# A change to a kernel

A Trainium2 kernel in Tile. Each change is traced through the code before it is run; then its result is given, and at the end why.

## The inputs

From the reference program:

~~~python
D_MODEL = 4096
BATCH = 1
SEQ = 256
DEPTH = 1
MIX_WIDTH = D_MODEL
NSA_WIDTH = D_MODEL // 2
GM_WIDTH = D_MODEL // 4
MEM_WIDTH = D_MODEL // 4
DH = 128
N_HEADS_NSA = NSA_WIDTH // DH
HEADS_PER_GROUP = 4
N_KV = N_HEADS_NSA // HEADS_PER_GROUP
KV_WIDTH = N_KV * DH
N_BRANCH = 3
CMP_LEN = 32
CMP_STRIDE = 16
SLC_BLOCK = 64
SLC_RATIO = SLC_BLOCK // CMP_STRIDE
TOP_N = 16
WINDOW = 512
Q_BLOCK = 128
CHUNK = 128
GM_GROUPS = 4
GM_DG = GM_WIDTH // GM_GROUPS
MEM_LEN = 256
MEM_HEADS = 4
MEM_DH = MEM_WIDTH // MEM_HEADS
LN_EPS = 1e-5
SPLIT_SIZES = (NSA_WIDTH,
               KV_WIDTH, KV_WIDTH,
               KV_WIDTH, KV_WIDTH,
               KV_WIDTH, KV_WIDTH,
               N_HEADS_NSA * N_BRANCH,
               NSA_WIDTH,
               GM_WIDTH, GM_WIDTH, GM_WIDTH,
               MEM_WIDTH, MEM_WIDTH)
IN_WIDTH = 2 * NSA_WIDTH + 6 * KV_WIDTH + N_HEADS_NSA * N_BRANCH + 3 * GM_WIDTH + 2 * MEM_WIDTH
_first_inputs = setup_inputs
~~~

The reference program's inputs, by name, type and shape:

~~~text
x: float32 [1, 256, 4096]
mem: float32 [1, 256, 4096]
w_in: float32 [4096, 12336]
w_cmp_k1: float32 [4096, 128]
w_cmp_k2: float32 [128, 128]
w_cmp_v1: float32 [4096, 128]
w_cmp_v2: float32 [128, 128]
pe_cmp_k: float32 [32, 128]
pe_cmp_v: float32 [32, 128]
gm_ln_g: float32 [1024]
gm_ln_b: float32 [1024]
w_spatial: float32 [4, 128, 128]
b_spatial: float32 [4, 128]
w_mem_kv: float32 [4096, 2048]
w_out: float32 [4096, 4096]
ln_g: float32 [4096]
ln_b: float32 [4096]
~~~

## The kernel

This version passes the check below.

~~~python
import heapq
from contextlib import ExitStack
import concourse.bass as bass
import concourse.tile as tile
from concourse import mybir
from concourse.masks import make_identity
from concourse._compat import with_exitstack
F32 = mybir.dt.float32
F32R = mybir.dt.float32r
AF = mybir.ActivationFunctionType
OP = mybir.AluOpType
AX = mybir.AxisListType
P = 128
D_MODEL = 4096
SEQ = 256
NT = SEQ // P
KT = D_MODEL // P
DH = 128
HEADS = 16
HG = 4
KV = 4
N_CMP = 15
CMP_STRIDE = 16
CMP_LEN = 32
GM_GROUPS = 4
LN_EPS = 1e-5
ZD = 5
W1, W2 = 4, 4
ALPHA = 2.0 ** 0.25
SCALE = DH ** -0.5
MSCALE = 256 ** -0.5
FAR = 1e30
GELU_C = 0.7978845608028654
GELU_A = 0.044715
O_Q, O_KC, O_VC, O_KS, O_VS, O_KW, O_VW, O_GATE = 0, 2048, 2560, 3072, 3584, 4096, 4608, 5120
O_ZN, O_U, O_V, O_ZG, O_QM, O_ZM = 5168, 7216, 8240, 9264, 10288, 11312
def slope(h):
    return 2.0 ** (-8.0 * (h + 1) / HEADS)
def bcast_rows(ap, n):
    return bass.AP(tensor=ap.tensor, offset=ap.offset, ap=[[0, P], [1, n]])
@with_exitstack
def decoder_layer(ctx: ExitStack, tc: tile.TileContext, x, mem, w_in, w_cmp_k1, w_cmp_k2, w_cmp_v1,
                  w_cmp_v2, pe_cmp_k, pe_cmp_v, gm_ln_g, gm_ln_b, w_spatial, b_spatial, w_mem_kv,
                  w_out, ln_g, ln_b, out):
    nc = tc.nc
    x2, mem2, out2 = x[0], mem[0], out[0]
    const = ctx.enter_context(tc.tile_pool(name="const", bufs=1))
    pages = ctx.enter_context(tc.tile_pool(name="pages", bufs=18))
    wp = ctx.enter_context(tc.tile_pool(name="wp", bufs=3))
    work = ctx.enter_context(tc.tile_pool(name="work", bufs=2))
    psum = ctx.enter_context(tc.tile_pool(name="psum", bufs=4, space=bass.MemoryType.PSUM))
    ctx.enter_context(tc.manual_schedule())
    def page(dtype, name):
        return pages.tile([P, 2048], dtype, name=name, tag="pg")
    def side_bank(name):
        return psum.tile([P, 512], F32, name=name, tag="sd", bufs=3)
    queue, seq, now = [], [0], [0]
    def later(fn, delay=1, cost=0.0):
        seq[0] += 1
        heapq.heappush(queue, (now[0] + delay, seq[0], cost, fn))
    def chain(items):
        items = [it if len(it) == 3 else (1,) + it for it in items]
        def go(i):
            items[i][2]()
            if i + 1 < len(items):
                later(lambda: go(i + 1), *items[i + 1][:2])
        later(lambda: go(0), *items[0][:2])
    BUDGET = 1.1
    def run_side():
        spent, kept = 0.0, []
        while queue and queue[0][0] <= now[0]:
            ready, s, cost, fn = heapq.heappop(queue)
            if cost and spent and spent + cost > BUDGET:
                kept.append((ready, s, cost, fn))
                continue
            spent += cost
            fn()
        for k in kept:
            heapq.heappush(queue, k)
    zeros = const.tile([P, 32], F32, name="zeros")
    nc.vector.memset(zeros, 0.0)
    def warm_up(n):
        ps = side_bank("ps_warm")
        for _ in range(n):
            nc.tensor.matmul(ps[:32, :P], zeros, zeros[:, 0:1].to_broadcast([P, P]), start=True, stop=True)
    ident = const.tile([P, P], F32, name="ident")
    make_identity(nc, ident)
    eps = const.tile([P, 1], F32, name="eps")
    nc.gpsimd.memset(eps, LN_EPS)
    dist = const.tile([P, SEQ], F32, name="dist")
    nc.gpsimd.iota(dist, pattern=[[-1, SEQ]], base=P, channel_multiplier=1,
                   allow_small_or_imprecise_dtypes=True)
    nc.gpsimd.affine_select(dist, dist, pattern=[[-1, SEQ]], base=P, channel_multiplier=1,
                            compare_op=OP.is_ge, fill=FAR)
    distc = const.tile([P, NT, N_CMP], F32, name="distc")
    nc.gpsimd.iota(distc, pattern=[[P, NT], [-CMP_STRIDE, N_CMP]], base=1 - CMP_LEN,
                   channel_multiplier=1, allow_small_or_imprecise_dtypes=True)
    nc.gpsimd.affine_select(distc, distc, pattern=[[P, NT], [-CMP_STRIDE, N_CMP]], base=1 - CMP_LEN,
                            channel_multiplier=1, compare_op=OP.is_ge, fill=FAR)
    maskc = const.tile([P, NT, N_CMP], F32, name="maskc")
    nc.gpsimd.memset(maskc, 1.0)
    nc.gpsimd.affine_select(maskc, maskc, pattern=[[P, NT], [-CMP_STRIDE, N_CMP]], base=1 - CMP_LEN,
                            channel_multiplier=1, compare_op=OP.is_ge, fill=0.0)
    alibic = const.tile([P, NT, HEADS, N_CMP], F32, name="alibic")
    def build_alibic():
        for h in range(HEADS):
            nc.vector.tensor_scalar_mul(alibic[:, :, h, :], distc, -slope(h))
    fst = const.tile([P, NT, 8, 6], F32, name="fst")
    lnc = const.tile([P, NT, 35], F32R, name="lnc")
    mv = const.tile([P, NT, 5], F32, name="mv")
    nc.gpsimd.memset(lnc.bitcast(F32), 0.0)
    nc.gpsimd.memset(lnc[:, :, 2:35:32].bitcast(F32), 1.0)
    gates = const.tile([P, NT, HEADS * 3], F32, name="gates")
    kcT = const.tile([P, KV, N_CMP], F32, name="kcT")
    vcn = const.tile([N_CMP, 2, KV * DH], F32R, name="vcn")
    wsT = const.tile([P, GM_GROUPS, P], F32, name="wsT")
    bT = const.tile([P, GM_GROUPS], F32, name="bT")
    fold = const.tile([P, 2, KV * N_CMP], F32, name="fold")
    idv = ident.rearrange("p (s g c) -> p s g c", s=2, g=KV)
    for a in range(2):
        nc.vector.tensor_tensor(fold[:, a].rearrange("p (g j) -> p g j", g=KV), idv[:, 0, :, a:a + N_CMP],
                                idv[:, 1, :, a:a + N_CMP], op=OP.add)
    peT = const.tile([P, 2, CMP_LEN], F32, name="peT")
    w2 = const.tile([P, 2, DH], F32, name="w2")
    def load_small():
        pe = work.tile([P, 2, 512], F32, name="pe", tag="nat")
        ws = work.tile([P, 2, 512], F32, name="ws", tag="nat")
        wsv = ws[:, 0, :].rearrange("p (g s) -> p g s", g=GM_GROUPS)
        for k, (dst, src) in enumerate((
                (w2[:, 0, :], w_cmp_k2), (w2[:, 1, :], w_cmp_v2), (pe[:CMP_LEN, 0, :DH], pe_cmp_k),
                (pe[:CMP_LEN, 1, :DH], pe_cmp_v), (pe[:GM_GROUPS, 0, DH:2 * DH], b_spatial),
                (wsv, w_spatial.rearrange("g t s -> t g s")))):
            later(lambda dst=dst, src=src: nc.sync.dma_start(dst, src), k + 1)
        later(lambda: nc.gpsimd.affine_select(wsv, wsv, pattern=[[0, GM_GROUPS], [-1, P]], base=0,
                                              channel_multiplier=1, compare_op=OP.is_ge, fill=0.0), 8)
        def t1():
            ps = side_bank("ps_small")
            nc.tensor.transpose(ps[:, 0:CMP_LEN], pe[:CMP_LEN, 0, :DH], ident[:CMP_LEN, :CMP_LEN])
            nc.tensor.transpose(ps[:, 32:32 + CMP_LEN], pe[:CMP_LEN, 1, :DH], ident[:CMP_LEN, :CMP_LEN])
            nc.tensor.transpose(ps[:, 64:64 + GM_GROUPS], pe[:GM_GROUPS, 0, DH:2 * DH],
                                ident[:GM_GROUPS, :GM_GROUPS])
            later(lambda: (nc.vector.tensor_copy(peT.rearrange("p a l -> p (a l)"), ps[:, 0:64]),
                           nc.vector.tensor_copy(bT, ps[:, 64:64 + GM_GROUPS])))
        def t2():
            ps = side_bank("ps_ws")
            for g in range(GM_GROUPS):
                nc.tensor.transpose(ps[:, g * P:(g + 1) * P], wsv[:, g, :], ident)
            later(lambda: nc.scalar.activation(wsT.rearrange("p g t -> p (g t)"), ps, AF.Copy))
        later(t1, 9, 0.3)
        later(t2, 11, 0.5)
    def split_from(src, hi, lo):
        nc.scalar.activation(hi, src, AF.Copy)
        nc.vector.tensor_tensor(lo, src, hi.bitcast(F32), op=OP.subtract)
    def product3(out, w, m, start, stop):
        nc.tensor.matmul(out, w[0], m[1], start=start, stop=False)
        nc.tensor.matmul(out, w[1], m[0], start=False, stop=False)
        nc.tensor.matmul(out, w[0], m[0], start=False, stop=stop)
    def load_rows(src, kg, name):
        t = work.tile([P, NT, 512], F32, name=name, tag="nat")
        nc.sync.dma_start(t, src[:, kg * 512:(kg + 1) * 512].rearrange("(t p) d -> p t d", p=P))
        return t
    def transposed_group(nat, pg, name, steps_between, halves=(0, 1)):
        pv = pg.rearrange("p (b s t) -> p b s t", b=4, s=2)
        def half(i):
            ps = side_bank(name)
            for b in range(2):
                for t in range(NT):
                    c = (2 * i + b) * P
                    nc.tensor.transpose(ps[:, b * SEQ + t * P:b * SEQ + (t + 1) * P],
                                        nat[:, t, c:c + P], ident)
            pb = ps.rearrange("p (b t) -> p b t", b=2)
            def evac():
                split_from(pb, pv[:, 2 * i:2 * i + 2, 0, :], pv[:, 2 * i:2 * i + 2, 1, :])
            if steps_between:
                later(evac)
            else:
                evac()
        if steps_between:
            chain([(0.45, lambda: half(0)), (0.45, lambda: half(1))])
        else:
            for i in halves:
                half(i)
    class Chunk:
        def __init__(self, w, col, width, ops, order, done, name, sums=None, scale=1.0):
            self.w, self.col, self.width, self.ops = w, col, width, ops
            self.order, self.done, self.name = order, done, name
            self.sums, self.scale = sums, scale
            self.acc = []
    chunks = []
    memp = [None] * 8
    xp = [None] * 8
    yp = {}
    def x_op(kt, part, t, src):
        return src[kt // 4][:, ((kt % 4) * 2 + part) * SEQ + t * P:((kt % 4) * 2 + part) * SEQ + (t + 1) * P]
    natural = list(range(KT))
    def add(w, col, width, src, done, name, order=natural):
        chunks.append(Chunk(w, col, width, src, order, done, name))
    def add_T(w, col, src, sums, done, name, scale=1.0):
        chunks.append(Chunk(w, col, 512, src, natural, done, name, sums, scale))
    def sum_block(c, b):
        a, dst = c.acc[b], c.sums(b)
        t = work.tile([P, 512], F32, name="rest", tag="y")[:, :SEQ]
        nc.scalar.activation(t, a[:, SEQ:], AF.Copy, scale=c.scale)
        nc.vector.scalar_tensor_tensor(dst, a[:, :SEQ], c.scale, t, op0=OP.mult, op1=OP.add)
    def buffer_T(name):
        t = [None]
        def sums(b):
            if b == 0:
                t[0] = work.tile([P, 4, SEQ], F32, name=name, tag="nat")
            return t[0][:, b]
        return t, sums
    kmT = [None]
    vm = [None]
    def add_km(j):
        t, sums = buffer_T("km")
        def done(c):
            if j == 0:
                kmT[0] = [page(F32R, "kmT").rearrange("p (b t) -> p b t", b=8) for _ in range(2)]
            for i in range(2):
                b = slice(4 * j + 2 * i, 4 * j + 2 * i + 2)
                split_from(t[0][:, 2 * i:2 * i + 2], kmT[0][0][:, b], kmT[0][1][:, b])
        add_T(w_mem_kv, 512 * j, memp, sums, done, f"km{j}")
    def done_vm(j):
        def f(c):
            if j == 0:
                vm[0] = [page(F32R, "vm").rearrange("p (t n) -> p t n", t=NT) for _ in range(2)]
            for i in range(NT):
                n = slice(j * 512, (j + 1) * 512)
                split_from(c.acc[i], vm[0][0][:, i, n], vm[0][1][:, i, n])
        return f
    def add_z(col, dst, name):
        t, sums = buffer_T("z")
        def done(c):
            d = dst()
            def sig(b):
                nc.scalar.activation(d[:, b], t[0][:, b], AF.Sigmoid)
                later(lambda: nc.vector.tensor_tensor(d[:, b], t[0][:, b], d[:, b], op=OP.mult))
            later(lambda: sig(slice(0, 2)), ZD)
            later(lambda: sig(slice(2, 4)), ZD + 1)
        add_T(w_in, col, xp, sums, done, name)
    zmT, qmT = [None] * 2, [None] * 2
    def add_zm(j):
        def dst():
            if j == 0:
                zmT[0] = page(F32, "zmT").rearrange("p (j b t) -> p j b t", j=2, b=4)
            return zmT[0][:, j]
        add_z(O_ZM + 512 * j, dst, f"zm{j}")
    def y_page(first, name):
        pg = page(F32R, name)
        yp[first // 4] = pg
        return pg.rearrange("p (b s t) -> p b s t", b=4, s=2)
    def gated(ps, z, dst, lo_dst, name):
        y = work.tile([P, 512], F32, name=name, tag="y")
        nc.vector.tensor_tensor(y.rearrange("p (b t) -> p b t", b=z.shape[1]), ps, z, op=OP.mult)
        yv = y.rearrange("p (b t) -> p b t", b=z.shape[1])
        later(lambda: split_from(yv, dst, lo_dst))
    def add_qm(j):
        t, sums = buffer_T("qm")
        def done(c):
            qmT[j] = page(F32R, "qmT").rearrange("p (b s t) -> p b s t", b=4, s=2)
            for i in range(2):
                b = slice(2 * i, 2 * i + 2)
                split_from(t[0][:, b], qmT[j][:, b, 0], qmT[j][:, b, 1])
            later(lambda: mem_attention(j), 1)
        add_T(w_in, O_QM + 512 * j, xp, sums, done, f"qm{j}", MSCALE)
    def mem_attention(j):
        yv = y_page(24 + 4 * j, f"y_mem{j}")
        prob, pT, ops = {}, {}, []
        def scores(t):
            ps = side_bank("ps_ms")
            for hh in range(2):
                for b in range(2):
                    blk = 2 * hh + b
                    product3(ps[:, hh * SEQ:(hh + 1) * SEQ],
                             [qmT[j][:, blk, s, t * P:(t + 1) * P] for s in range(2)],
                             [kmT[0][s][:, 4 * j + blk, :] for s in range(2)], b == 0, b == 1)
            def soft():
                nm = work.tile([P, 8], F32, name="nm", tag="st", bufs=6)
                nc.vector.tensor_reduce(nm[:, 0:2], ps.rearrange("p (h m) -> p h m", h=2), axis=AX.X,
                                        op=OP.max, negate=True)
                pr = work.tile([P, 512], F32, name="pm", tag="sm", bufs=5)
                prob[t] = pr
                def exps():
                    for hh in range(2):
                        nc.scalar.activation(pr[:, hh * SEQ:(hh + 1) * SEQ], ps[:, hh * SEQ:(hh + 1) * SEQ], AF.Exp,
                                             bias=nm[:, hh:hh + 1], accum_out=nm[:, 2 + hh:3 + hh])
                def norm():
                    nc.vector.reciprocal(nm[:, 4:6], nm[:, 2:4])
                    for hh in range(2):
                        nc.vector.tensor_scalar_mul(pr[:, hh * SEQ:(hh + 1) * SEQ],
                                                    pr[:, hh * SEQ:(hh + 1) * SEQ], nm[:, 4 + hh:5 + hh])
                later(exps)
                later(norm, 2)
            later(soft)
        def trans(hh):
            ps = side_bank("ps_mt")
            for m in range(2):
                for t in range(NT):
                    nc.tensor.transpose(ps[:, m * SEQ + t * P:m * SEQ + (t + 1) * P],
                                        prob[t][:, hh * SEQ + m * P:hh * SEQ + (m + 1) * P], ident)
            pt = work.tile([P, 2, 512], F32R, name="pTm", tag="pT", bufs=2)
            pT[hh] = pt
            later(lambda: split_from(ps, pt[:, 0], pt[:, 1]))
        def pv(hh):
            ps = side_bank("ps_mo")
            for b in range(2):
                for m in range(2):
                    n = ((2 * j + hh) * 2 + b) * P
                    product3(ps[:, b * SEQ:(b + 1) * SEQ], [vm[0][s][:, m, n:n + P] for s in range(2)],
                             [pT[hh][:, s, m * SEQ:(m + 1) * SEQ] for s in range(2)], m == 0, m == 1)
            later(lambda: gated(ps.rearrange("p (b t) -> p b t", b=2), zmT[0][:, j, 2 * hh:2 * hh + 2, :],
                                yv[:, 2 * hh:2 * hh + 2, 0, :], yv[:, 2 * hh:2 * hh + 2, 1, :], "ym"))
        chain([(1.3, lambda: scores(0)), (1.3, lambda: scores(1)), (4, 0.45, lambda: trans(0)),
               (0.45, lambda: trans(1)), (1.3, lambda: pv(0)), (1.3, lambda: pv(1))])
    def add_cmp(which):
        t, sums = buffer_T("c")
        def done(c):
            blk = []
            def half(a):
                pe = peT[:, which, a * CMP_STRIDE:(a + 1) * CMP_STRIDE]
                u = work.tile([P, 4, SEQ], F32, name="cpe", tag="nat") if a == 0 else t[0]
                blk.append(page(F32R, f"blk{which}").rearrange("p (s n) -> p s n", s=2))
                nc.vector.tensor_tensor(u.rearrange("p g (j l) -> p (g j) l", l=CMP_STRIDE),
                                        t[0].rearrange("p g (j l) -> p (g j) l", l=CMP_STRIDE),
                                        pe[:, None, :].to_broadcast([P, 64, CMP_STRIDE]), op=OP.add)
                uv = u.rearrange("p g t -> p (g t)")
                later(lambda: split_from(uv, blk[a][:, 0], blk[a][:, 1]))
            half(0)
            later(lambda: half(1))
            later(lambda: compress(which, blk), 2)
        add_T(w_in, (O_KC, O_VC)[which], xp, sums, done, ("kc", "vc")[which])
    def compress(which, blk):
        w1d = (w_cmp_k1, w_cmp_v1)[which]
        acc, w1, w1s, osb = [None], {}, {}, [None]
        def load(i):
            w1[i] = page(F32, "w1").rearrange("p (l h) -> p l h", h=P)
            nc.sync.dma_start(w1[i], w1d[i * 2048:(i + 1) * 2048, :].rearrange("(l p) h -> p l h", p=P))
        def parts(i, j):
            if j == 0:
                w1s[i] = page(F32R, "w1s").rearrange("p (l s h) -> p l s h", s=2, h=P)
            l = slice(4 * j, 4 * j + 4)
            k = slice((8 * i + 4 * j) % 16, (8 * i + 4 * j) % 16 + 4)
            split_from(w1[i // 2][:, k], w1s[i][:, l, 0], w1s[i][:, l, 1])
        def mm(i):
            if i == 0:
                acc[0] = side_bank("ps_h")
            for l in range(8 * i, 8 * i + 8):
                a, r = divmod(l, CMP_STRIDE)
                rows = blk[a].rearrange("p s (c l) -> p (s c) l", l=CMP_STRIDE)[:, :, r]
                nc.tensor.matmul(acc[0][:, a * 256:(a + 1) * 256], rows, w1s[i][:, l % 8].rearrange("p s h -> p (s h)"),
                                 start=(r == 0), stop=(r == CMP_STRIDE - 1))
        def out():
            osb[0] = work.tile([P, 512], F32, name="osb", tag="y")
            nc.scalar.activation(osb[0], acc[0], AF.Copy)
        def add():
            acc[0] = side_bank("ps_h2")
            for q in range(4):
                nc.tensor.matmul(acc[0][:, :n], osb[0][:, q * P:(q + 1) * P], fold[:, q // 2], start=(q == 0),
                                 stop=(q == 3))
        n = KV * N_CMP
        t = work.tile([P, 2, n], F32, name="gelu", tag="gelu", bufs=1)
        def gelu():
            nc.scalar.activation(t[:, 0, :], acc[0][:, :n], AF.Copy)
            nc.vector.tensor_tensor(t[:, 1, :], t[:, 0, :], t[:, 0, :], op=OP.mult)
            nc.vector.tensor_tensor(t[:, 1, :], t[:, 1, :], t[:, 0, :], op=OP.mult)
            nc.vector.scalar_tensor_tensor(t[:, 1, :], t[:, 1, :], GELU_A, t[:, 0, :], op0=OP.mult, op1=OP.add)
            nc.scalar.activation(t[:, 1, :], t[:, 1, :], AF.Tanh, scale=GELU_C)
        def gelu2():
            nc.vector.tensor_scalar(t[:, 1, :], t[:, 1, :], 1.0, 0.5, op0=OP.add, op1=OP.mult)
            nc.vector.tensor_tensor(t[:, 1, :], t[:, 1, :], t[:, 0, :], op=OP.mult)
        def second():
            ps = side_bank("ps_c2")
            if which == 0:
                nc.tensor.matmul(ps[:, :n], w2[:, 0, :], t[:, 1, :], start=True, stop=True)
                later(lambda: nc.vector.tensor_copy(kcT.rearrange("p g j -> p (g j)"), ps[:, :n]))
            else:
                for g in range(KV):
                    nc.tensor.matmul(ps[:N_CMP, g * DH:(g + 1) * DH], t[:, 1, g * N_CMP:(g + 1) * N_CMP],
                                     w2[:, 1, :], start=True, stop=True)
                later(lambda: split_from(ps[:N_CMP, :], vcn[:, 0], vcn[:, 1]))
        load(0)
        load(1)
        later(lambda: parts(0, 0), 1)
        later(lambda: parts(0, 1), 2)
        items = [(4, 0, lambda: None)]
        for i in range(4):
            if i < 3:
                items.append((0, 0, lambda i=i: parts(i + 1, 0)))
            items.append((0, 0.9, lambda i=i: mm(i)))
            if i < 3:
                items.append((1, 0, lambda i=i: parts(i + 1, 1)))
                items.append((1, 0, lambda: None))
        chain(items + [(0, out), (0.4, add), (0, gelu), (0, lambda: None), (0, gelu2), (0.4, second)])
    kswT, vsw = [None], [None]
    def add_k(br):
        def sums(b):
            if kswT[0] is None:
                kswT[0] = page(F32, "kswT").rearrange("p (g r t) -> p g r t", g=KV, r=2)
            return kswT[0][:, b, br, :]
        add_T(w_in, (O_KS, O_KW)[br], xp, sums, lambda c: None, ("ks", "kw")[br])
    def done_v(br, lo, hi, src=0):
        def f(c):
            if vsw[0] is None:
                vsw[0] = [page(F32R, "vsw").rearrange("p (r t n) -> p r t n", r=2, t=NT) for _ in range(2)]
            for i in range(NT):
                split_from(c.acc[i][:, src:src + hi - lo], vsw[0][0][:, br, i, lo:hi], vsw[0][1][:, br, i, lo:hi])
        return f
    def done_vg(c):
        done_v(1, 280, 512)(c)
        for i in range(NT):
            nc.vector.tensor_copy(gates[:, i, :], c.acc[i][:, 232:280])
        later(lambda: nc.scalar.activation(gates, gates, AF.Sigmoid), 2)
    zq = {}
    def add_zn(g):
        def dst():
            zq[g] = page(F32, f"zq{g}").rearrange("p (a h t) -> p a h t", a=2, h=HG)
            return zq[g][:, 0]
        add_z(O_ZN + 512 * g, dst, f"zn{g}")
    def add_q(g):
        add_T(w_in, O_Q + 512 * g, xp, lambda b: zq[g][:, 1, b], lambda c: nsa(g), f"q{g}", SCALE)
    def nsa(g):
        yv = y_page(4 * g, f"y_nsa{g}")
        zT, qT = zq[g][:, 0], zq[g][:, 1]
        a, b = (nsa_block(g, t, yv, zT, qT) for t in range(NT))
        items = [a["cmp"], b["cmp"]] + a["scores"] + b["scores"][:3] + a["norm"] + a["out"]
        items += b["scores"][3:] + b["norm"] + b["out"]
        chain(items)
    def nsa_block(g, t, yv, zT, qT):
        nk = (t + 1) * P
        d = dist[:, SEQ - nk:]
        hu = 2 - t
        s = work.tile([P, 64], F32, name="coef", tag="coef", bufs=4)
        pc = work.tile([P, HG, 16], F32, name="pc", tag="pc", bufs=4)
        pcv = pc[:, :, :N_CMP]
        probs, pT, o = {}, {}, [None]
        def cmp_scores():
            ps = side_bank("ps_sc")
            for h in range(HG):
                nc.tensor.matmul(ps[:, h * N_CMP:(h + 1) * N_CMP], qT[:, h, t * P:(t + 1) * P], kcT[:, g, :],
                                 start=True, stop=True)
            def soft():
                nc.vector.tensor_tensor(pcv, ps[:, :HG * N_CMP].rearrange("p (h j) -> p h j", h=HG),
                                        alibic[:, t, 4 * g:4 * g + 4, :], op=OP.add)
                nc.vector.tensor_reduce(s[:, 48:52], pcv, axis=AX.X, op=OP.max, negate=True)
                nc.vector.tensor_tensor(pcv, pcv, s[:, 48:52, None].to_broadcast([P, HG, N_CMP]), op=OP.add)
            def fin():
                nc.vector.tensor_tensor(pcv, pcv, maskc[:, t, None, :].to_broadcast([P, HG, N_CMP]), op=OP.mult)
                nc.vector.tensor_reduce(s[:, 0:12:3], pcv, axis=AX.X, op=OP.add)
            later(soft, 1)
            later(lambda: nc.scalar.activation(pcv, pcv, AF.Exp), 2)
            later(fin, 3)
        def scores(u):
            ps = side_bank("ps_s")
            p = work.tile([P, hu, 2, nk], F32, name="p", tag="sm", bufs=5)
            psv = ps.rearrange("p (h r k) -> p h r k", h=hu, r=2)
            for i in range(hu):
                h = hu * u + i
                probs[h] = p[:, i]
                nc.tensor.matmul(psv[:, i], qT[:, h, t * P:(t + 1) * P], kswT[0][:, g, :, :nk], start=True, stop=True)
            def soft():
                for i in range(hu):
                    nc.vector.scalar_tensor_tensor(p[:, i], d[:, None, :].to_broadcast([P, 2, nk]),
                                                   -slope(4 * g + hu * u + i), psv[:, i], op0=OP.mult, op1=OP.add)
                nc.vector.tensor_reduce(s[:, 24 + 2 * hu * u:24 + 2 * hu * (u + 1)],
                                        p.rearrange("p h r k -> p (h r) k"), axis=AX.X, op=OP.max, negate=True)
            def exps():
                for i in range(hu):
                    h = hu * u + i
                    for r in range(2):
                        nc.scalar.activation(p[:, i, r], p[:, i, r], AF.Exp,
                                             bias=s[:, 24 + 2 * h + r:25 + 2 * h + r],
                                             accum_out=s[:, 3 * h + 1 + r:3 * h + 2 + r])
            later(soft, 1)
            later(exps, 2)
        def coefs():
            nc.vector.tensor_scalar_max(s[:, 0:12], s[:, 0:12], 1e-30)
            nc.vector.reciprocal(s[:, 12:24], s[:, 0:12])
            nc.vector.tensor_tensor(s[:, 12:24], s[:, 12:24], gates[:, t, 12 * g:12 * g + 12], op=OP.mult)
            nc.vector.tensor_tensor(pcv, pcv, s[:, 12:24:3, None].to_broadcast([P, HG, N_CMP]), op=OP.mult)
        def weigh(h):
            for r in range(2):
                nc.vector.tensor_scalar_mul(probs[h][:, r], probs[h][:, r], s[:, 13 + 3 * h + r:14 + 3 * h + r])
        def trans(r, kb):
            ps = side_bank("ps_pt")
            n = P if r < 2 else N_CMP
            for h in range(HG):
                src = probs[h][:, r, kb * P:(kb + 1) * P] if r < 2 else pcv[:, h]
                nc.tensor.transpose(ps[:n, h * P:(h + 1) * P], src, ident)
            pt = work.tile([P, 2, 512], F32R, name="pT", tag="pT", bufs=2)
            pT[r, kb] = pt[:n]
            later(lambda: split_from(ps[:n], pt[:n, 0], pt[:n, 1]))
        terms = [(2, 0)] + [(r, kb) for kb in range(t + 1) for r in range(2)]
        def pv(i):
            r, kb = terms[i]
            if i == 0:
                o[0] = side_bank("ps_o")
            d = slice(g * DH, (g + 1) * DH)
            w = [vcn[:, s, d] if r == 2 else vsw[0][s][:, r, kb, d] for s in range(2)]
            product3(o[0], w, [pT[r, kb][:, s] for s in range(2)], i == 0, i == len(terms) - 1)
            if i == len(terms) - 1:
                later(lambda: gated(o[0].rearrange("p (b t) -> p b t", b=HG), zT[:, :, t * P:(t + 1) * P],
                                    yv[:, :, 0, t * P:(t + 1) * P], yv[:, :, 1, t * P:(t + 1) * P], "yn"))
        out = [(1, 0.45, lambda: trans(*terms[0])), (0, 0.45, lambda: trans(*terms[1]))]
        for i in range(len(terms)):
            out.append((1, 0.65, lambda i=i: pv(i)))
            if i + 2 < len(terms):
                out.append((0, 0.2, lambda i=i: trans(*terms[i + 2])))
        return {"cmp": (0, 0.2, cmp_scores),
                "scores": [(1, 0.86, lambda u=u: scores(u)) for u in range(HG // hu)],
                "norm": [(3, 0, coefs), (1, 0, lambda: (weigh(0), weigh(1))), (1, 0, lambda: (weigh(2), weigh(3)))],
                "out": out}
    vraw, svb, gmst = [None], [None], [None]
    def done_gv(j):
        def f(c):
            if j == 0:
                vraw[0] = page(F32, "vraw").rearrange("p (t n) -> p t n", t=NT)
                gmst[0] = const.tile([P, NT, 2, 6], F32, name="gmst")
            for i in range(NT):
                nc.scalar.activation(vraw[0][:, i, j * 512:(j + 1) * 512], c.acc[i], AF.Copy)
                nc.vector.bn_stats(gmst[0][:, i, j, :], c.acc[i])
            if j == 1:
                gm_norm()
        return f
    def gm_norm():
        gb = [work.tile([P, 2, 512], F32, name=n, tag="nat") for n in ("gmg", "gmb")]
        gv = [t.rearrange("p a n -> p (a n)") for t in gb]
        nc.sync.dma_start(gv[0], bcast_rows(gm_ln_g, 1024))
        nc.sync.dma_start(gv[1], bcast_rows(gm_ln_b, 1024))
        mv = const.tile([P, NT, 4], F32, name="gmmv")
        def stats():
            for i in range(NT):
                nc.vector.bn_aggr(mv[:, i, 0:2], gmst[0][:, i].rearrange("p a s -> p (a s)"))
                nc.scalar.activation(mv[:, i, 2:3], mv[:, i, 1:2], AF.Sqrt, bias=eps)
        def stats2():
            for i in range(NT):
                nc.vector.reciprocal(mv[:, i, 3:4], mv[:, i, 2:3])
        def norm(i):
            v = vraw[0][:, i, :]
            nc.vector.tensor_scalar(v, v, mv[:, i, 0:1], mv[:, i, 3:4], op0=OP.subtract, op1=OP.mult)
        def affine(i, k, op):
            v = vraw[0][:, i, :]
            nc.vector.tensor_tensor(v, v, gv[k], op=op)
        def spatial(i, gp):
            ps = side_bank("ps_sv")
            for g in range(2):
                n = (2 * gp + g) * 256
                nc.tensor.matmul(ps[:, g * 256:(g + 1) * 256], wsT[:, 2 * gp + g, :], vraw[0][:, i, n:n + 256],
                                 start=True, stop=True)
            def evac():
                if svb[0] is None:
                    svb[0] = page(F32, "svb").rearrange("p (t n) -> p t n", t=NT)
                for g in range(2):
                    n = (2 * gp + g) * 256
                    nc.vector.tensor_scalar_add(svb[0][:, i, n:n + 256], ps[:, g * 256:(g + 1) * 256],
                                                bT[:, 2 * gp + g:2 * gp + g + 1])
            later(evac)
        items = [(0, stats), (0, lambda: None), (0, stats2), (0, lambda: norm(0)), (0, lambda: norm(1))]
        items += [(0, lambda i=i, k=k, op=op: affine(i, k, op)) for i in range(NT)
                  for k, op in ((0, OP.mult), (1, OP.add))]
        items += [(0.9, lambda i=i, gp=gp: spatial(i, gp)) for gp in range(2) for i in range(NT)]
        chain(items)
    def done_zg(j):
        def f(c):
            z = work.tile([P, NT, 512], F32, name="zg", tag="nat")
            for i in range(NT):
                nc.scalar.activation(z[:, i, :], c.acc[i], AF.Sigmoid)
            def times():
                for i in range(NT):
                    nc.vector.tensor_tensor(z[:, i, :], c.acc[i], z[:, i, :], op=OP.mult)
            def gate():
                for i in range(NT):
                    n = svb[0][:, i, j * 512:(j + 1) * 512]
                    nc.vector.tensor_tensor(n, n, z[:, i, :], op=OP.mult)
            later(times, 1)
            later(gate, 2)
        return f
    def done_u(j):
        def f(c):
            nat = work.tile([P, NT, 512], F32, name="yg", tag="nat")
            for i in range(NT):
                nc.vector.tensor_tensor(nat[:, i, :], c.acc[i], svb[0][:, i, j * 512:(j + 1) * 512], op=OP.mult)
            yv = y_page(16 + 4 * j, f"y_gm{j}")
            def evac(i, ps):
                split_from(ps.rearrange("p (b t) -> p b t", b=2), yv[:, 2 * i:2 * i + 2, 0, :],
                           yv[:, 2 * i:2 * i + 2, 1, :])
            def half(i):
                ps = side_bank("ps_yg")
                for b in range(2):
                    for t in range(NT):
                        n = (2 * i + b) * P
                        nc.tensor.transpose(ps[:, b * SEQ + t * P:b * SEQ + (t + 1) * P], nat[:, t, n:n + P], ident)
                later(lambda: evac(i, ps))
            chain([(0.45, lambda: half(0)), (0.45, lambda: half(1))])
        return f
    res, gb = [None] * 4, [None] * 2
    xr, gr = {}, {}
    def res_of(i, n):
        return res[2 * i + n // 4][:, (n % 4) * 512:(n % 4 + 1) * 512]
    def before_out(n):
        xr[n] = load_rows(x2, n, "xr")
        gr[n] = work.tile([P, NT, 512], F32, name="gr", tag="nat")[:, 0, :]
        nc.sync.dma_start(gr[n], bcast_rows(ln_g[n * 512:(n + 1) * 512], 512))
    def load_gb(s):
        t = page(F32, "gbraw")
        gb[s] = page(F32R, "gb")
        nc.gpsimd.memset(t[0:35], 0.0)
        for p0 in (0, 32):
            for r, n, v in ((0, 2, ln_g), (2, 1, ln_b)):
                v = v[s * 2048:(s + 1) * 2048]
                nc.sync.dma_start(t[p0 + r:p0 + r + n], bass.AP(tensor=v.tensor, offset=v.offset,
                                                                ap=[[0, n], [1, 2048]]))
        def parts(q):
            c = slice(q * 512, (q + 1) * 512)
            nc.scalar.activation(gb[s][0:35, c], t[0:35, c], AF.Copy)
            nc.vector.tensor_tensor(gb[s][32:35, c], t[32:35, c], gb[s][32:35, c].bitcast(F32), op=OP.subtract)
        for q in range(4):
            later(lambda q=q: parts(q), 4 + 2 * q)
    def residual(n, i, acc):
        if n % 4 == 0:
            res[2 * i + n // 4] = page(F32, f"res{i}_{n}")
        r = res_of(i, n)
        nc.vector.scalar_tensor_tensor(r, xr[n][:, i, :], ALPHA, acc, op0=OP.mult, op1=OP.add)
        nc.vector.bn_stats(fst[:, i, n, :], r)
    def times_g(n, i):
        r = res_of(i, n)
        nc.vector.tensor_tensor(r, r, gr[n], op=OP.mult)
    def done_out(n):
        def f(c):
            residual(n, 0, c.acc[0])
            later(lambda: residual(n, 1, c.acc[1]), 1)
            later(lambda: times_g(n, 0), 2)
            later(lambda: times_g(n, 1), 3)
        return f
    lnr = [None] * NT
    def ln_coefs(i, meanwhile):
        nc.vector.bn_aggr(mv[:, i, 0:2], fst[:, i].rearrange("p a s -> p (a s)"))
        nc.scalar.activation(mv[:, i, 2:3], mv[:, i, 1:2], AF.Sqrt, bias=eps)
        meanwhile()
        nc.vector.reciprocal(mv[:, i, 3:4], mv[:, i, 2:3])
        nc.vector.scalar_tensor_tensor(mv[:, i, 4:5], mv[:, i, 0:1], -1.0, mv[:, i, 3:4], op0=OP.mult, op1=OP.mult)
        nmr = mv[:, i, 4:5].to_broadcast([P, 2])
        nc.vector.tensor_copy(lnc[:, i, 0:33:32], nmr)
        nc.vector.tensor_tensor(lnc[:, i, 1:34:32], nmr, lnc[:, i, 0:33:32].bitcast(F32), op=OP.subtract)
    def ln_rows(i):
        ps = side_bank("ps_lnc")
        nc.tensor.transpose(ps[:35, :P], lnc[:, i, :].bitcast(F32), ident)
        lnr[i] = work.tile([35, P], F32R, name="lnr", tag="lnr", bufs=2)
        nc.scalar.activation(lnr[i], ps[:35, :P], AF.Copy)
    def ln_piece(i, n):
        ps = side_bank("ps_ln")
        c = slice((n % 4) * 512, (n % 4 + 1) * 512)
        nc.tensor.matmul(ps, lnr[i], gb[n // 4][0:35, c], start=True, stop=True)
        def out():
            r = res_of(i, n)
            nc.vector.scalar_tensor_tensor(r, r, mv[:, i, 3:4], ps, op0=OP.mult, op1=OP.add)
            nc.sync.dma_start(out2[i * P:(i + 1) * P, n * 512:(n + 1) * 512], r)
        return out
    for j in range(2):
        add_km(j)
    for j in range(2):
        add(w_mem_kv, 1024 + 512 * j, 512, memp, done_vm(j), f"vm{j}")
    for j in range(2):
        add_zm(j)
    for j in range(2):
        add_qm(j)
    add_cmp(0)
    add_cmp(1)
    add_k(0)
    add(w_in, O_VS, 512, xp, done_v(0, 0, 512), "vs")
    add_k(1)
    add(w_in, O_VW, 280, xp, done_v(1, 0, 280), "vw")
    add(w_in, O_VW + 280, 280, xp, done_vg, "vg")
    for g in range(KV):
        add_zn(g)
        add_q(g)
    for j in range(2):
        add(w_in, O_V + 512 * j, 512, xp, done_gv(j), f"gv{j}")
    for j in range(2):
        add(w_in, O_ZG + 512 * j, 512, xp, done_zg(j), f"zg{j}")
    for j in range(2):
        add(w_in, O_U + 512 * j, 512, xp, done_u(j), f"u{j}")
    y_order = list(range(24, 32)) + list(range(0, 16)) + list(range(16, 24))
    for n in range(8):
        add(w_out, 512 * n, 512, yp, done_out(n), f"out{n}", y_order)
    KG = 2
    LEAD = 6
    NS = KT // KG
    steps = [(c, k) for c in chunks for k in range(0, KT, KG)]
    nsteps = len(steps)
    tail = nsteps - NS
    raw, parts = {}, {}
    def load(i, pieces=1):
        if i >= nsteps:
            return
        c, k = steps[i]
        t = wp.tile([P, KG, 512], F32, name="w", tag="w", bufs=4)
        r0 = c.order[k] * P
        src = c.w[r0:r0 + KG * P, c.col:c.col + c.width].rearrange("(k p) n -> p k n", p=P)
        for q in range(pieces):
            ks = slice(q * KG // pieces, (q + 1) * KG // pieces)
            nc.sync.dma_start(t[:, ks, :c.width], src[:, ks])
        raw[i] = t
    def split(i, j):
        if i >= nsteps:
            return
        c = steps[i][0]
        kind = "wppywpps"[(i - tail) % 8] if i >= tail else "w"
        if kind == "p":
            if j == 0:
                parts[i] = page(F32R, "wt").rearrange("p (j s n) -> p j s n", j=KG, s=2)
            hi, lo = parts[i][:, j, 0], parts[i][:, j, 1]
        elif kind == "y":
            t = work.tile([P, 2, 512], F32R, name="wt", tag="pT", bufs=2)
            hi, lo = t[:, 0], t[:, 1]
        elif kind == "s":
            hi, lo = (work.tile([P, 512], F32R, name="wt", tag="sm", bufs=5) for _ in range(2))
        else:
            hi = wp.tile([P, 512], F32R, name="wh", tag="wh", bufs=4)
            lo = wp.tile([P, 512], F32R, name="wl", tag="wl", bufs=4)
        split_from(raw[i][:, j, :c.width], hi[:, :c.width], lo[:, :c.width])
        parts[i, j] = hi, lo
    def new_acc(c):
        c.acc.append(psum.tile([P, 512], F32, name="acc", tag="acc", bufs=5))
    def products_T(i, half):
        c, k = steps[i]
        for b in (2 * half, 2 * half + 1):
            if k == 0:
                new_acc(c)
            for j in range(KG):
                kt = c.order[k + j]
                x = c.ops[kt // 4][:, (kt % 4) * 512:(kt % 4 + 1) * 512]
                hi, lo = (w[:, b * P:(b + 1) * P] for w in parts[i, j])
                if k + j < KT - 1:
                    nc.tensor.matmul(c.acc[b], hi, x, start=(k + j == 0), stop=False)
                nc.tensor.matmul(c.acc[b][:, :SEQ], lo, x[:, :SEQ], start=False, stop=False)
                if k + j == KT - 1:
                    nc.tensor.matmul(c.acc[b], hi, x, start=False, stop=True)
            if k == KT - KG:
                if b:
                    sum_block(c, b - 1)
                if b == 3:
                    later(lambda: sum_block(c, 3), 0)
    def products(i, j, tiles=range(NT)):
        c, k = steps[i]
        if c.sums:
            return products_T(i, j)
        hi, lo = parts[i, j]
        kt = c.order[k + j]
        first, last = k + j == 0, k + j == KT - 1
        for t in tiles:
            a = c.acc[t][:, :c.width]
            xh, xl = x_op(kt, 0, t, c.ops), x_op(kt, 1, t, c.ops)
            product3(a, (xh, xl), (hi[:, :c.width], lo[:, :c.width]), first, last)
    mnat = {}
    mnat[0] = work.tile([P, NT, 512], F32, name="mn", tag="nat")
    rows0 = mem2[:, 0:512].rearrange("(t p) d -> p t d", p=P)
    nc.sync.dma_start(mnat[0][:, :, 0:256], rows0[:, :, 0:256])
    load(0, 2)
    nc.sync.dma_start(mnat[0][:, :, 256:512], rows0[:, :, 256:512])
    load(1)
    mnat[1] = load_rows(mem2, 1, "mn")
    load(2)
    warm_up(W1)
    memp[0] = page(F32R, "mem0")
    transposed_group(mnat[0], memp[0], "ps_m", False, (0,))
    warm_up(W2)
    split(0, 0)
    split(0, 1)
    for i in range(tail):
        now[0] = i
        c, k = steps[i]
        if k == 0 and not c.sums:
            for _ in range(NT):
                new_acc(c)
        load(i + 3)
        if i < 16 and i % 2 == 0 and i // 2 + 2 < 8:
            mnat[i // 2 + 2] = load_rows(mem2, i // 2 + 2, "mn")
        if c.name.startswith("out") and k == 12:
            before_out(int(c.name[3:]))
        if c.name in ("out2", "out3") and k == 8:
            load_gb(int(c.name[3:]) - 2)
        split(i + 1, 0)
        if c.sums:
            split(i + 1, 1)
        products(i, 0)
        if not c.sums:
            split(i + 1, 1)
        products(i, 1)
        if i < 16 and i % 2 == 0 and i // 2 + 1 < 8:
            g = i // 2 + 1
            if g == 1:
                transposed_group(mnat[0], memp[0], "ps_m", False, (1,))
            memp[g] = page(F32R, f"mem{g}")
            transposed_group(mnat[g], memp[g], "ps_m", False)
        if i == 17:
            build_alibic()
            load_small()
        if c.name == "vm1" and k % 4 == 0:
            g = k // 4
            xp[g] = page(F32R, f"x{g}")
            nat = load_rows(x2, g, "xn")
            later(lambda nat=nat, g=g: transposed_group(nat, xp[g], "ps_x", True), 1)
        if k == KT - KG:
            later(lambda c=c: c.done(c), LEAD + 1 if c.name == "out6" else 1)
        run_side()
    c = chunks[-1]
    for _ in range(NT):
        new_acc(c)
    for k in range(NS + LEAD):
        i = tail + k
        now[0] = i
        load(i + 3)
        if k == LEAD + 5:
            before_out(7)
            nc.scalar.activation(mv[:, 0, 2:3], eps, AF.Sqrt)
        split(i + 1, 0)
        if k == NS + 2:
            ln_rows(0)
        if k < NS:
            products(i, 0, (0,))
        if k >= LEAD:
            products(i - LEAD, 0, (1,))
        split(i + 1, 1)
        if k < NS:
            products(i, 1, (0,))
        if k >= NS + 2:
            ln_piece(0, 2 * (k - NS - 2))()
        if k >= LEAD:
            products(i - LEAD, 1, (1,))
        if k == NS - 1:
            residual(7, 0, c.acc[0])
            ln_coefs(0, lambda: times_g(7, 0))
        if k >= NS + 2 and k < NS + LEAD - 1:
            ln_piece(0, 2 * (k - NS) - 3)()
        run_side()
    assert not queue, len(queue)
    ends = [ln_piece(0, n) for n in range(2 * LEAD - 5, 8)]
    residual(7, 1, c.acc[1])
    ln_coefs(1, lambda: times_g(7, 1))
    for f in ends:
        f()
    ln_rows(1)
    for n in range(8):
        ln_piece(1, n)()
_INS = ["x", "mem", "w_in", "w_cmp_k1", "w_cmp_k2", "w_cmp_v1", "w_cmp_v2", "pe_cmp_k", "pe_cmp_v",
        "gm_ln_g", "gm_ln_b", "w_spatial", "b_spatial", "w_mem_kv", "w_out", "ln_g", "ln_b"]
_OUTS = [((1, SEQ, D_MODEL), "float32")]
def kernel(**inputs):
    import numpy as _np
    import concourse.bacc as _bacc
    import concourse.tile as _tile
    from concourse import mybir as _mybir
    from concourse.bass_utils import run_bass_kernel_spmd as _run
    nc = _bacc.Bacc("TRN2", target_bir_lowering=False, num_devices=1, dynamic_dma_scratch_size=1024)
    arrays, args = {}, []
    for name in _INS:
        a = _np.ascontiguousarray(inputs[name])
        arrays[f"in_{name}_dram"] = a
        args.append(nc.dram_tensor(f"in_{name}_dram", a.shape, _mybir.dt.from_np(a.dtype), kind="ExternalInput").ap())
    for i, (shape, dtype) in enumerate(_OUTS):
        dt = _mybir.dt.from_np(_np.dtype(dtype))
        args.append(nc.dram_tensor(f"out_{i}_dram", shape, dt, kind="ExternalOutput").ap())
    with _tile.TileContext(nc) as tc:
        decoder_layer(tc, *args)
    r = _run(nc, [arrays], core_ids=[0])
    return r.results[0]["out_0_dram"]
~~~

## The check

Each version is built for the chip and then run in the instruction-level simulator with its race detector on. The run must end, and the outputs must be finite and agree with the reference within bounds. A version can fail by a data race, a semaphore race, a deadlock, NaN or inf, wrong values, a read of memory that it has not written, or a refusal by the build. The simulator fills memory that was never written with NaN and refuses most reads of bytes that still belong to an earlier tile. Tile gives a tile its slot at its first write; tiles of one tag take their slots in the order in which the code first writes them, while other ready work may be reordered; a deadlock over slots is found when the kernel is built.

## Change 1, to the kernel above

~~~diff
--- before.py
+++ after.py
@@ -101,17 +101,13 @@
     nc.gpsimd.memset(maskc, 1.0)
     nc.gpsimd.affine_select(maskc, maskc, pattern=[[P, NT], [-CMP_STRIDE, N_CMP]], base=1 - CMP_LEN,
                             channel_multiplier=1, compare_op=OP.is_ge, fill=0.0)
-    alibic = const.tile([P, NT, HEADS, N_CMP], F32, name="alibic")
-    def build_alibic():
-        for h in range(HEADS):
-            nc.vector.tensor_scalar_mul(alibic[:, :, h, :], distc, -slope(h))
     fst = const.tile([P, NT, 8, 6], F32, name="fst")
     lnc = const.tile([P, NT, 35], F32R, name="lnc")
     mv = const.tile([P, NT, 5], F32, name="mv")
     nc.gpsimd.memset(lnc.bitcast(F32), 0.0)
     nc.gpsimd.memset(lnc[:, :, 2:35:32].bitcast(F32), 1.0)
     gates = const.tile([P, NT, HEADS * 3], F32, name="gates")
-    kcT = const.tile([P, KV, N_CMP], F32, name="kcT")
+    kw3 = const.tile([P, SEQ], F32, name="kw3")
     vcn = const.tile([N_CMP, 2, KV * DH], F32R, name="vcn")
     wsT = const.tile([P, GM_GROUPS, P], F32, name="wsT")
     bT = const.tile([P, GM_GROUPS], F32, name="bT")
@@ -372,7 +368,7 @@
             ps = side_bank("ps_c2")
             if which == 0:
                 nc.tensor.matmul(ps[:, :n], w2[:, 0, :], t[:, 1, :], start=True, stop=True)
-                later(lambda: nc.vector.tensor_copy(kcT.rearrange("p g j -> p (g j)"), ps[:, :n]))
+                later(lambda: nc.vector.tensor_copy(keys_cs()[:, :, 1:16], ps[:, :n].rearrange("p (g j) -> p g j", g=KV)))
             else:
                 for g in range(KV):
                     nc.tensor.matmul(ps[:N_CMP, g * DH:(g + 1) * DH], t[:, 1, g * N_CMP:(g + 1) * N_CMP],
@@ -391,12 +387,19 @@
                 items.append((1, 0, lambda i=i: parts(i + 1, 1)))
                 items.append((1, 0, lambda: None))
         chain(items + [(0, out), (0.4, add), (0, gelu), (0, lambda: None), (0, gelu2), (0.4, second)])
-    kswT, vsw = [None], [None]
+    vsw, keys = [None], [None]
+    KC = 16 + SEQ
+    def keys_page():
+        if keys[0] is None:
+            keys[0] = page(F32, "keys")
+        return keys[0]
+    def keys_cs():
+        return keys_page()[:, :KV * KC].rearrange("p (g k) -> p g k", g=KV)
+    def keys_w(g):
+        return kw3 if g == 3 else keys_page()[:, KV * KC + g * SEQ:KV * KC + (g + 1) * SEQ]
     def add_k(br):
         def sums(b):
-            if kswT[0] is None:
-                kswT[0] = page(F32, "kswT").rearrange("p (g r t) -> p g r t", g=KV, r=2)
-            return kswT[0][:, b, br, :]
+            return keys_w(b) if br else keys_cs()[:, b, 16:KC]
         add_T(w_in, (O_KS, O_KW)[br], xp, sums, lambda c: None, ("ks", "kw")[br])
     def done_v(br, lo, hi, src=0):
         def f(c):
@@ -422,7 +425,7 @@
         yv = y_page(4 * g, f"y_nsa{g}")
         zT, qT = zq[g][:, 0], zq[g][:, 1]
         a, b = (nsa_block(g, t, yv, zT, qT) for t in range(NT))
-        items = [a["cmp"], b["cmp"]] + a["scores"] + b["scores"][:3] + a["norm"] + a["out"]
+        items = a["scores"] + b["scores"][:3] + a["norm"] + a["out"]
         items += b["scores"][3:] + b["norm"] + b["out"]
         chain(items)
     def nsa_block(g, t, yv, zT, qT):
@@ -433,36 +436,44 @@
         pc = work.tile([P, HG, 16], F32, name="pc", tag="pc", bufs=4)
         pcv = pc[:, :, :N_CMP]
         probs, pT, o = {}, {}, [None]
-        def cmp_scores():
-            ps = side_bank("ps_sc")
-            for h in range(HG):
-                nc.tensor.matmul(ps[:, h * N_CMP:(h + 1) * N_CMP], qT[:, h, t * P:(t + 1) * P], kcT[:, g, :],
-                                 start=True, stop=True)
-            def soft():
-                nc.vector.tensor_tensor(pcv, ps[:, :HG * N_CMP].rearrange("p (h j) -> p h j", h=HG),
-                                        alibic[:, t, 4 * g:4 * g + 4, :], op=OP.add)
-                nc.vector.tensor_reduce(s[:, 48:52], pcv, axis=AX.X, op=OP.max, negate=True)
-                nc.vector.tensor_tensor(pcv, pcv, s[:, 48:52, None].to_broadcast([P, HG, N_CMP]), op=OP.add)
+        def cmp_soft():
+            nc.vector.tensor_reduce(s[:, 48:52], pcv, axis=AX.X, op=OP.max, negate=True)
+            nc.vector.tensor_tensor(pcv, pcv, s[:, 48:52, None].to_broadcast([P, HG, N_CMP]), op=OP.add)
             def fin():
                 nc.vector.tensor_tensor(pcv, pcv, maskc[:, t, None, :].to_broadcast([P, HG, N_CMP]), op=OP.mult)
                 nc.vector.tensor_reduce(s[:, 0:12:3], pcv, axis=AX.X, op=OP.add)
-            later(soft, 1)
-            later(lambda: nc.scalar.activation(pcv, pcv, AF.Exp), 2)
-            later(fin, 3)
+            later(lambda: nc.scalar.activation(pcv, pcv, AF.Exp), 1)
+            later(fin, 2)
         def scores(u):
-            ps = side_bank("ps_s")
             p = work.tile([P, hu, 2, nk], F32, name="p", tag="sm", bufs=5)
-            psv = ps.rearrange("p (h r k) -> p h r k", h=hu, r=2)
+            k0 = N_CMP + nk
+            banks = []
             for i in range(hu):
                 h = hu * u + i
                 probs[h] = p[:, i]
-                nc.tensor.matmul(psv[:, i], qT[:, h, t * P:(t + 1) * P], kswT[0][:, g, :, :nk], start=True, stop=True)
+                ps = side_bank("ps_s")
+                pw = ps[:, k0:k0 + nk] if t == 0 else side_bank("ps_w")[:, :nk]
+                q = qT[:, h, t * P:(t + 1) * P]
+                nc.tensor.matmul(ps[:, :k0], q, keys_cs()[:, g, 1:16 + nk], start=True, stop=True)
+                nc.tensor.matmul(pw, q, keys_w(g)[:, :nk], start=True, stop=True)
+                banks.append((ps, pw))
             def soft():
                 for i in range(hu):
-                    nc.vector.scalar_tensor_tensor(p[:, i], d[:, None, :].to_broadcast([P, 2, nk]),
-                                                   -slope(4 * g + hu * u + i), psv[:, i], op0=OP.mult, op1=OP.add)
+                    h = hu * u + i
+                    ps, pw = banks[i]
+                    nc.vector.scalar_tensor_tensor(pcv[:, h], distc[:, t], -slope(4 * g + h), ps[:, :N_CMP],
+                                                   op0=OP.mult, op1=OP.add)
+                    if t == 0:
+                        nc.vector.scalar_tensor_tensor(p[:, i], d[:, None, :].to_broadcast([P, 2, nk]), -slope(4 * g + h),
+                                                       ps[:, N_CMP:k0 + nk].rearrange("p (r k) -> p r k", r=2),
+                                                       op0=OP.mult, op1=OP.add)
+                    else:
+                        for r, sc in enumerate((ps[:, N_CMP:k0], pw)):
+                            nc.vector.scalar_tensor_tensor(p[:, i, r], d, -slope(4 * g + h), sc, op0=OP.mult, op1=OP.add)
                 nc.vector.tensor_reduce(s[:, 24 + 2 * hu * u:24 + 2 * hu * (u + 1)],
                                         p.rearrange("p h r k -> p (h r) k"), axis=AX.X, op=OP.max, negate=True)
+                if u == HG // hu - 1:
+                    cmp_soft()
             def exps():
                 for i in range(hu):
                     h = hu * u + i
@@ -505,8 +516,7 @@
             out.append((1, 0.65, lambda i=i: pv(i)))
             if i + 2 < len(terms):
                 out.append((0, 0.2, lambda i=i: trans(*terms[i + 2])))
-        return {"cmp": (0, 0.2, cmp_scores),
-                "scores": [(1, 0.86, lambda u=u: scores(u)) for u in range(HG // hu)],
+        return {"scores": [(1, 0.9, lambda u=u: scores(u)) for u in range(HG // hu)],
                 "norm": [(3, 0, coefs), (1, 0, lambda: (weigh(0), weigh(1))), (1, 0, lambda: (weigh(2), weigh(3)))],
                 "out": out}
     vraw, svb, gmst = [None], [None], [None]
@@ -793,7 +803,6 @@
             memp[g] = page(F32R, f"mem{g}")
             transposed_group(mnat[g], memp[g], "ps_m", False)
         if i == 17:
-            build_alibic()
             load_small()
         if c.name == "vm1" and k % 4 == 0:
             g = k // 4
~~~

### Trace

1. Hunks in order.
   - Constants: `alibic` and `build_alibic` go, `kcT` goes, and `kw3` [P, 256] F32 arrives in `const` (bufs=1).
   - `compress.second`: for `which == 0` the copy out of `ps` now targets `keys_cs()[:, :, 1:16]`.
   - Keys: `kswT` becomes one page `keys` (tag `pg`) plus `kw3`, with accessors `keys_cs` and `keys_w`; `add_k.sums` writes through them.
   - `nsa`: the `cmp` items leave the chain.
   - `nsa_block`: `cmp_scores` becomes `cmp_soft`, called from the last `soft`. `scores(u)` takes two `sd` banks and issues a joint matmul for compressed and selected keys plus one for the window.
   - Return dict: no `cmp`; the scores cost is 0.9.
   - Main loop: the call `build_alibic()` goes.

2. Layout of `keys`. `KC = 272`, so `KV * KC = 1088`; the three window rows end at 1088 + 768 = 1856, inside 2048. Group g has column 0 unused, 1..15 compressed and 16..271 selected. The reader takes `keys_cs()[:, g, 1:16 + nk]`, 143 columns for t=0 and 271 for t=1. Column 0 is never read. `keys_w(3)` is `kw3`, and `sums(3)` of `kw` writes all 256 of its columns. All four groups have writers under those names.

3. When is `keys` first written, and does its page fit? Let E be the last step of chunk `kc`. `done` runs at E+1 and `compress` at E+3. The chain starts at E+7, with `mm(0)` at E+7, `mm(1)` at E+9, `mm(2)` at E+11, `mm(3)` at E+13, `out` E+14, `add` E+15, `gelu` E+16, `gelu2` E+18, `second` E+19 and the copy E+20, budget aside. Chunk `ks` ends at E+32, so the page is claimed some twelve steps earlier than `kswT` was. Around E+20 the live pages are `xp` 8, `y_mem` 2, `blk1` 2, `w1` 2, `w1s` 1 and `keys` 1, making 16. A second `w1s` at E+23 makes 17, and `mm(0)` then frees one. The limit is 18. It fits.

4. Matmuls and PSUM. For t=0, `ps[:, :143]` and `ps[:, 143:271]` share one 2 KiB bank, both with `start=True`. The PSUM page of the Trainium skill says that the flag clears the bank's written bits and not its data; neither group accumulates after its own single product, so the first result survives. For t=1, `ps[:, :271]` and `pw[:, :256]` are separate banks. All widths are under 512. The operands are F32 on both sides in SBUF and the output is PSUM: legal.

5. Score evacuation. `pcv[:, h]` is [P, 15], `distc[:, t]` is [P, 15] and `ps[:, :15]` matches. For t=0, `ps[:, 15:271]` splits as (2, 128), matching `p[:, i]`. For t=1, `ps[:, 15:271]` and `pw` are 256 wide, matching `d`. Each instruction has only one PSUM tensor input. The value is score minus slope times distance, as `alibic` gave; FAR times a slope stays finite in fp32.

6. Do three `sd` slots suffice? Each `scores(u)` holds two banks: two heads for t=0, or `ps` and `pw` for t=1. Its `soft` is queued at delay 1 before the chain queues the next item, so in the next step `soft` has the smaller sequence number and is written before the next two banks are claimed. Before `b["scores"][3:]`, the `gated` read of `o` is likewise queued ahead. At the two opening `trans` items two banks are held and both evacuations precede `pv(0)`. No cycle appears.

7. Order of `cmp_soft`, `fin` and `coefs`. `coefs` reads `s[:, 0:12]`; apart from `coefs` itself, columns 0, 3, 6 and 9 are written only by `nc.vector.tensor_reduce(s[:, 0:12:3], pcv, ...)` in `fin`. Does `fin` come first? For block a (t=0) the last scores item is at step S, so `soft` is S+1, Exp S+2 and `fin` S+3. Three items of b follow, then `(3, 0, coefs)`, so `coefs` is at S+6 or later. That closes for block a.

8. Block b (t=1), `hu = 1`, with four score items. The chain holds `items += b["scores"][3:] + b["norm"] + b["out"]`, so `coefs` directly follows `scores(3)`. At step S, `go(i)` runs `scores(3)`, which queues `soft` (ready S+1) and `exps` (ready S+2). Then `later(lambda: go(i + 1), *items[i + 1][:2])` queues `coefs` with ready S+3 and a sequence number n taken at step S. At S+1 `soft` runs and, as `u == HG // hu - 1`, calls `cmp_soft`, which queues Exp with delay 1 (ready S+2) and `later(fin, 2)`: ready S+3, with a sequence number above n.

9. The queue's key is `(now[0] + delay, seq[0], cost, fn)`, so at S+3 both are ready and the lower sequence wins: `coefs` runs before `fin`. Could the budget turn this round? A deferral needs a nonzero cost; `soft`, `coefs` and `fin` all have cost 0, and deferring `scores(3)` shifts all of them together. So the inversion holds in every group.

10. Consequence. `nc.vector.tensor_scalar_max(s[:, 0:12], s[:, 0:12], 1e-30)` is written before any write of columns 0, 3, 6 and 9 of this `s`. Dependencies follow code order, so `fin` becomes a later write after the read, and no reordering can bring it forward. The other eight columns are written by `accum_out` in `exps` (S+2 at the latest). In the previous code `b["cmp"]` stood at the chain's head, many steps earlier.

11. What do those bytes hold? Tag `coef` has four buffers. Group 0's two tiles take the first two slots, so group 0's block b uses a slot never used before and the four columns hold the NaN fill. The max, the reciprocal and the product with `gates` carry it into `s[:, 12:24:3]`, and `pcv` is multiplied by it, then transposed and fed to the product with `vcn`. In groups 2 and 3 the slot would hold an earlier tile's bytes, but group 0 comes first.

12. Remaining places. `maskc` and `distc` are still built; dropping `build_alibic` leaves no reader of `alibic`. `pc` and `coef` keep four buffers. Nothing further appears.

13. Weighing. Layout, banks and page counts close. The certain fault is step 9: in block b `coefs` precedes `fin` on an equal-ready tie, reading four never-written columns. The first meeting is in group 0, where the fill is NaN, so the forecast is NaN on the way; a report as an unwritten read is the nearest alternative.

Verdict before the run: it produces NaN or inf (chance of passing: 4 in 100).

### Result

The version read memory that it had not written, or went out of bounds.

~~~text
RuntimeError: Attempt to read data for sbuf tensor coef_7844 (id: 1540) accessed memory that's partially uninitialized
~~~

## Trying a fix

Steps 8 to 10 found it: block b's `coefs` precedes `fin`, so `tensor_scalar_max` reads `s[:, 0:12]` with columns 0, 3, 6 and 9 unwritten. `coef_7844` is that `coef` tile, and eight written columns make it "partially uninitialized". The repair must queue `fin` earlier.

~~~diff
--- before.py
+++ after.py
@@ -444,5 +444,5 @@
                 nc.vector.tensor_reduce(s[:, 0:12:3], pcv, axis=AX.X, op=OP.add)
             later(lambda: nc.scalar.activation(pcv, pcv, AF.Exp), 1)
-            later(fin, 2)
+            later(fin, 1)
         def scores(u):
             p = work.tile([P, hu, 2, nk], F32, name="p", tag="sm", bufs=5)
~~~

With S the step of `scores(3)`, Exp and `fin` are now both ready at S+2, Exp with the lower sequence number, and `coefs` stays at S+3. Delaying `coefs` in both blocks would instead push block b's last key read in group 3 behind the claim of `vraw`, making 19 pages against 18. The chain's timing is untouched here. The remaining risk is a fault that the early stop hid, in the values. Chance of passing: 90 in 100.

The patched version passed the check.

The run confirms that the patch cures the read; the page count of a delayed `coefs` and the chip, where it was not run, stay untested. "must queue `fin` earlier" is too strong: moving `coefs` past the tie would serve. "making 19 pages against 18" is false: when `vraw` is claimed, `y_nsa3` is still unwritten, so 17 pages become 18, and `keys` is read for the last time before `y_nsa3` is written.

## Why change 1 failed

The rule: of two callbacks with equal ready step that the budget does not defer, the heap writes the one queued first, and a read written before its producer is not ordered behind it. Before the change, `b["cmp"]` at the chain's head put `fin` many steps ahead of `coefs`. Dependencies follow code order, so a chip (not run) would take stale bytes as compressed denominators: wrong results.

The trace in hindsight. The cause was found, but the predicted symptom was not the reported one. Steps 7 to 10 decided it and hold. Step 13 is false in "the forecast is NaN on the way": the simulator refused the read itself, an outcome that the step ranked only as "the nearest alternative". Step 11 falls with it where it lets the max, the reciprocal and the product carry the NaN onward: the read was refused, so nothing was carried. The failing run does not test the values of the bank sharing in step 4, though the patched version passes with it. The build, which finds a deadlock over slots, had already accepted the slots of steps 3 and 6.

To carry over. When work moves to another callback of a step-delayed queue, recompute the ready step and the sequence number of its last write against the first reader, for each block shape; an equal ready step goes to whichever was queued first, unless its cost defers it.
